# A change to a kernel

A Trainium2 kernel in Tile. Each change is traced through the code before it is run; then its result is given, and at the end why.

## The inputs

From the reference program:

~~~python
D_MODEL = 1024
BATCH = 1
SEQ = 512
DEPTH = 2
GRID_W = 64
CTX_LEN = 256
D_MIX = D_MODEL
BRANCH_W = D_MIX // 2
A_HEADS = 8
A_QK = BRANCH_W // (2 * A_HEADS)
A_V = 2 * A_QK
CONV_W = 3
C_HEADS = 8
C_HEAD_DIM = BRANCH_W // C_HEADS
NA_KH = 8
NA_KW = 16
D_GROUPS = 8
D_GROUP_W = BRANCH_W // D_GROUPS
Q_BLOCK = 128
ROPE_BASE = 10000.0
EPS = 1e-6
N_EVEN = (DEPTH + 1) // 2
N_ODD = DEPTH // 2
EVEN_IN = 8 * BRANCH_W
ODD_IN = 6 * BRANCH_W
DEPTH_2 = 1
SSD_HEADS = 8
SSD_HEAD_DIM = 64
SSD_D = SSD_HEADS * SSD_HEAD_DIM
SSD_GROUPS = 2
SSD_STATE = 128
SSD_CONV = 4
SSD_CHUNK = 128
SSD_CONV_DIM = SSD_D + 2 * SSD_GROUPS * SSD_STATE
SSD_COLS = SSD_D + SSD_CONV_DIM + SSD_HEADS
RWKV_HEADS = 8
RWKV_HEAD_DIM = 64
RWKV_D = RWKV_HEADS * RWKV_HEAD_DIM
DECAY_LORA = 64
AAA_LORA = 64
GATE_LORA = 128
RWKV_COLS = 3 * RWKV_D + DECAY_LORA + AAA_LORA + GATE_LORA
RWKV_GN_EPS = 64e-5
D_MIX_2 = SSD_D + RWKV_D
D_IN = SSD_COLS + RWKV_COLS
D_FF = 2816
FFN_CONV = 3
NORM_EPS = 1e-6
def setup_inputs(seed=0):
    out = dict(first_inputs(seed))
    for name, value in second_inputs(seed + 1).items():
        if name != "x":
            out[name + "_2"] = value
    return out
def setup_inputs(seed=0):
    import zlib
    import numpy as np
    out = dict(_drawn_inputs(seed))
    spreads = {}
    factors = {'lam_a': 8.0,
     'rpb_c': 6.343,
     'ssd_conv_b_2': 3.525,
     'ssd_d_2': 3.027,
     'rwkv_w2_2': 8.0,
     'rwkv_a0_2': 4.118,
     'rwkv_k_k_2': 3.667,
     'rwkv_k_a_2': 2.803,
     'rwkv_ln_w_2': 3.634,
     'rwkv_ln_b_2': 8.0,
     'ffn_conv_b_2': 3.793}
    for name, (base, spread) in spreads.items():
        noise = np.random.default_rng([zlib.crc32(name.encode()), seed]).standard_normal(out[name].shape)
        drawn = base * np.exp(spread * noise) if base else spread * noise
        out[name] = __import__('jax').numpy.asarray(drawn.astype(out[name].dtype))
    for name, factor in factors.items():
        out[name] = (out[name] * factor).astype(out[name].dtype)
    return out
~~~

## The kernel

This version passes the check below. Parts that the changes do not touch are left out, as marked.

~~~python
import math
import numpy as np
import concourse.bass as bass
import concourse.tile as tile
from concourse import mybir
F32 = mybir.dt.float32
F32R = mybir.dt.float32r
BF16 = mybir.dt.bfloat16
AF = mybir.ActivationFunctionType
ALU = mybir.AluOpType
AX = mybir.AxisListType
PSUM = bass.MemoryType.PSUM
P = 128
T = 512
L = 256
TA = T + L
EPS = 1e-6
PV = {}
_n = 0
for _name, _w in (
    ("npre0", 8), ("bmod0", 16), ("bmod1", 16), ("npre1", 8), ("pmix", 8), ("pffn", 8), ("subln", 1), ("conv", 12),
    ("scw", 32), ("scb", 8), ("snorm", 4), ("sd", 4), ("mu", 14), ("w0", 4), ("a0", 4),
# ... lines 23 to 26 left out
NPV = _n
def f32(ap):
    return ap.bitcast(F32)
def chain(gens):
    for g in gens:
        yield from g
def drain(g):
    for _ in g:
        pass
def mix(a, b):
    for t in a:
        yield t
        u = next(b, None)
        if u is not None:
            yield u
    yield from b
def weave(main, fill, all=True):
    left = 0.0
    for need in main:
        if callable(need):
            while not need():
                t = next(fill)
                left -= t[0] if isinstance(t, tuple) else t
            continue
        left += need
        while left > 0:
            t = next(fill, None)
            if t is None:
                left = 0.0
            else:
                left -= t[0] if isinstance(t, tuple) else t
    if all:
        drain(fill)
class Sched:
    def __init__(self):
        self.now = 0.0
    def until(self, t):
        return 0.0, max(0.0, t - self.now)
    def run(self, lanes, fill, ratio=0.0):
        owed, cur, ready, free = 0.0, None, {g: self.now for g in lanes}, self.now
        def step(g):
            t = next(g, None)
            if t is not None:
                pe, t = t if isinstance(t, tuple) else (0.0, t) if callable(t) else (t, 0.0)
                self.now += pe
                t = (pe, t if t is None or callable(t) else self.now + t)
            return t
        def can(r):
            return r() if callable(r) else r <= self.now
# ... lines 76 to 97 left out
class Part:
    def __init__(self, hi, lo, make=None):
        self.hl, self.make = (hi, lo), make
    def get(self):
        if self.make is not None:
            g, self.make = self.make, None
            drain(g)
        return self.hl
class Kern:
    q0, q1, q2, q3 = 4.2, 3.0, 0.8, 4.0
    l1, l2, lp, gs, gt, gz = 1.8, 0.6, 0.75, 0.9, 2.0, 2.0
    def __init__(self, tc, I, O, dbg):
        self.tc, self.nc, self.I, self.O, self.D = tc, tc.nc, I, O, dbg or {}
    def dbg(self, name, ap):
        if name in self.D:
            self.nc.sync.dma_start(self.D[name], ap)
    def wchunk(self, src, to=None):
        nc = self.nc
        raw = self.wp.tile([P, 1024], F32, name="wraw", bufs=2)
        nc.sync.dma_start(raw[:], src)
        hi, lo = to or (self.wp.tile([P, 1024], F32R, name="w" + s, bufs=2) for s in ("hi", "lo"))
        nc.scalar.copy(hi[:], raw[:])
        nc.vector.tensor_tensor(lo[:], raw[:], f32(hi[:]), op=ALU.subtract)
        return hi, lo
# ... lines 122 to 136 left out
    def part(self):
        return [self.ch.tile([P, 8, 256], F32R, name="ch", bufs=8) for _ in range(2)]
    def split(self, hi, lo, src):
        self.nc.scalar.copy(hi, src)
        self.nc.vector.tensor_tensor(lo, src, f32(hi), op=ALU.subtract)
    def setup(self, cp):
        nc, I = self.nc, self.I
        c = cp.tile([P, 8, 2], F32, name="c")
        nc.scalar.dma_start(c[:], I["cT"])
        self.pv = cp.tile([P, NPV], F32, name="pv")
        nc.scalar.dma_start(self.pv[:], I["pv"])
        self.idn = cp.tile([P, P], F32, name="idn")
        nc.scalar.dma_start(self.idn[:], I["idn"])
        self.sel = cp.tile([P, 2], F32, name="sel")
        nc.scalar.dma_start(self.sel[:], I["sel"])
        self.eps = cp.tile([P, 1], F32, name="eps")
        nc.vector.memset(self.eps[:], EPS)
        self.mhalf = cp.tile([P, 16], F32, name="mhalf")
        nc.vector.memset(self.mhalf[:], -0.5)
        self.bones = cp.tile([P, P], F32, name="bones")
# ... lines 157 to 159 left out
        one = cp.tile([P, 1], F32, name="one")
        nc.vector.memset(one[:], 1.0)
        self.ones = one[:].to_broadcast([P, P])
        th = cp.tile([P, 8, 2], F32, name="cth")
        nc.scalar.activation(th[:], c[:], AF.Tanh, scale=0.5)
        nc.vector.tensor_scalar(th[:], th[:], 0.5, 0.5, op0=ALU.mult, op1=ALU.add)
        self.sc = cp.tile([P, 8, 32], F32, name="silc")
        nc.vector.memset(self.sc[:], 0.0)
        nc.vector.tensor_tensor(self.sc[:, :, 0:2], th[:], c[:], op=ALU.mult)
    def pvc(self, name, j=0):
        o = PV[name] + j
        return self.pv[:, o:o + 1]
    def mod_row(self, l, g, bank, sp, raws, nraw):
        nc = self.nc
        row = sp("row")
        for m in range(2):
            acc = bank()
            for kk in range(2):
                raw = raws.tile([P, 1024], F32, name="wraw", bufs=nraw)
# ... lines 179 to 187 left out
    def rows(sp):
        return lambda name: sp.tile([P, 512], F32, name=name, bufs=2 if name == "gb" else 1)
    def mod_cols(self, l, vec, bank, sp, raws, nraw=2, halves=(0, 1)):
# ... lines 191 to 211 left out
    def gates(self, l, Gs, bank, sp, raws, nraw):
        nc = self.nc
        for h in range(2):
            for row in self.mod_row(l, 4 + h, bank, sp, raws, nraw):
                if isinstance(row, float):
                    yield row
            bm = sp("gb")
            nc.sync.dma_start(bm[:], self.I["bmod"][l:l + 1, 2048 + h * 512:2560 + h * 512].partition_broadcast(P))
            npo = sp("gb")
            nc.sync.dma_start(npo[:], self.I["npost"][l:l + 1, h * 512:(h + 1) * 512].partition_broadcast(P))
            for s, G in enumerate(Gs):
                pt = bank()
                nc.tensor.matmul(pt[:], self.sel[:, s:s + 1].to_broadcast([P, P]), row[:], start=True, stop=True)
                cs = slice(h * 512, (h + 1) * 512)
                nc.vector.tensor_tensor(G[:, cs], pt[:], bm[:], op=ALU.add)
                nc.vector.tensor_tensor(G[:, cs], G[:, cs], npo[:], op=ALU.mult)
                yield 0.9
    def rstd(self, sp, x, junk):
        nc = self.nc
        r = sp.tile([P, 1], F32, name="rstd", bufs=8)
        nc.scalar.activation(junk, x, AF.Square, scale=1.0 / 32, accum_out=r[:])
        nc.gpsimd.tensor_tensor(r[:], r[:], self.eps[:], op=ALU.add)
        nc.gpsimd.tensor_tensor(r[:], r[:], self.mhalf[:, 0:1], op=ALU.pow)
        return r
    def rsqrt_bc(self, sp, t, src, n, scale, add=None, least=None):
        nc = self.nc
        nc.vector.transpose(t[:, 0:n], src)
        r = sp.tile([P, 16], F32, name="rq", bufs=2)
        m = n // 32
        v = t[:, 0:n:32]
        if least is None:
            nc.vector.tensor_scalar(r[:, 0:m], v, scale, add, op0=ALU.mult, op1=ALU.add)
        else:
            nc.vector.tensor_scalar(r[:, 0:m], v, least, None, op0=ALU.max)
        nc.gpsimd.tensor_tensor(r[:, 0:m], r[:, 0:m], self.mhalf[:, 0:m], op=ALU.pow)
        nc.vector.transpose(t[:, 0:n].rearrange("p (m k) -> p m k", k=32), r[:, 0:m].unsqueeze(2).to_broadcast([P, m, 32]))
    def norm(self, x, y, sp):
        nc = self.nc
        r = self.rstd(sp, x, y)
        nc.scalar.activation(y, x, AF.Copy, scale=r[:])
    def norm_T(self, xs, tmp, bank, hl, scale, bias, j2s=range(4)):
        nc = self.nc
        hi, lo = hl
        for j2 in j2s:
            pt = bank()
            if bias is not None:
                uu = tmp()
            for jj in range(2):
                for i in range(2):
                    j = j2 * 2 + jj
                    nc.tensor.transpose(pt[:, jj * 256 + i * P:jj * 256 + (i + 1) * P], xs[:, i, j * P:(j + 1) * P], self.idn[:])
            for jj in range(2):
                j = j2 * 2 + jj
                src = pt[:, jj * 256:(jj + 1) * 256]
                if bias is None:
                    nc.scalar.activation(hi[:, j, :], src, AF.Copy, scale=scale(j))
                    nc.vector.scalar_tensor_tensor(lo[:, j, :], src, scale(j), f32(hi[:, j, :]), op0=ALU.mult, op1=ALU.subtract)
                else:
                    u = uu[:, jj * 256:(jj + 1) * 256]
                    nc.scalar.activation(hi[:, j, :], src, AF.Identity, scale=scale(j), bias=bias(j))
                    if j % 4 == 3:
                        nc.scalar.activation(u, src, AF.Identity, scale=scale(j), bias=bias(j))
                    else:
                        nc.vector.tensor_scalar(u, src, scale(j), bias(j), op0=ALU.mult, op1=ALU.add)
                    (nc.vector if j % 4 == 1 else nc.gpsimd).tensor_tensor(lo[:, j, :], u, f32(hi[:, j, :]), op=ALU.subtract)
            yield 0.45
    def out_proj(self, src, ks, tiles, pos, lhs, sp, done, last=4, extra=None):
        mm = self.nc.tensor.matmul
        def step(n, k, w, i, po):
            a, b = lhs(i, k)
            for h in range(2):
                cs = slice(h * 512, (h + 1) * 512)
                mm(po[:, cs], a, w[0][:, cs], start=(n == 0), stop=False)
                mm(po[:, cs], a, w[1][:, cs], start=False, stop=False)
                mm(po[:, cs], b, w[0][:, cs], start=False, stop=(n == len(ks) - 1))
        m = len(ks) - last
        for n in range(m):
            w = self.wchunk(src[ks[n]])
            for i, po in zip(tiles, pos):
                step(n, ks[n], w, i, po)
            yield 1.3 * len(tiles)
        ws, run = [], []
        for k in ks[m:]:
            if sp is None:
                t = self.ch.tile([P, 2, 1024], F32R, name="ch", bufs=8)
            else:
                t = sp.tile([P, 2, 1024], F32R, name="wl", bufs=last)
            ws.append(self.wchunk(src[k], (t[:, 0], t[:, 1])))
        for i, po in zip(tiles, pos):
            for n in range(last):
                step(m + n, ks[m + n], ws[n], i, po)
                yield 1.3
                if n and extra is not None:
                    extra(i)
            run.append(done(i, po))
            next(run[-1])
            if len(run) > 1:
                drain(run[-2])
            next(run[-1])
        drain(run[-1])
    def resid(self, sp, po, G, x, out):
        nc = self.nc
        t = sp.tile([P, 1024], F32, name="rt", bufs=3)
        r = self.rstd(sp, po[:], t[:])
        yield
        nc.vector.scalar_tensor_tensor(t[:], po[:], r[:], G, op0=ALU.mult, op1=ALU.mult)
        nc.vector.tensor_tensor(out, t[:], x, op=ALU.add)
        yield
    def xs_tile(self):
        return self.ch.tile([P, 2, 1024], F32, name="ch", bufs=8)
    def next_part(self, xs, scale, bias):
        def make():
            part.hl = self.part()
            yield from self.norm_T(xs, self.tr[0], self.tr[1], part.hl, scale, bias)
        part = Part(None, None, make())
        return part
    def early(self, pp, sp, xn, when):
        t = []
        def bank():
            if not t:
                t.append(pp.tile([P, 1024], F32, name="po"))
            t.append(None)
            return t[0][:, len(t) % 2 * 512:len(t) % 2 * 512 + 512]
        def extra(i):
            if i in when:
                self.tr = (lambda: sp.tile([P, 1024], F32, name="rt", bufs=3), bank)
                for _ in range(2):
                    next(xn[when[i]].make, None)
        return extra
    def layer0(self):
        tc, nc, I = self.tc, self.nc, self.I
        mm = nc.tensor.matmul
        cp = self.cp
        V_, S_, G_ = nc.vector, nc.scalar, nc.gpsimd
        nlam = cp.tile([P, 1], F32, name="nlam")
        lam_init = 0.8 - 0.6 * math.exp(-0.3 * 0)
        sub = cp.tile([P, 1], F32, name="sub")
        V_.tensor_scalar(sub[:], self.pvc("subln"), (1.0 - lam_init) * 0.5, None, op0=ALU.mult)
        vec0 = cp.tile([P, 2, 16], F32, name="vec0")
        vec1 = cp.tile([P, 2, 16], F32, name="vec1")
        self.vec1 = vec1
        xn = [Part(*self.part()) for _ in range(3)]
        xa = self.ch.tile([P, 4, 1024], F32, name="m16", bufs=1)
        xb = self.ch.tile([P, 2, 1024], F32, name="m8", bufs=1)
        xs = (xa[:, 0:2], xa[:, 2:4], xb)
        def trans(p, tmp, bank, j2s):
            s = p // 2
            return self.norm_T(xs[p], tmp, bank, xn[p].hl, lambda j: vec0[:, 0, j * 2 + s:j * 2 + s + 1],
                               lambda j: vec0[:, 1, j * 2 + s:j * 2 + s + 1], j2s)
        with tc.tile_pool(name="n0", bufs=1) as sp, tc.tile_pool(name="n0p", bufs=6, space=PSUM, reuse_waits="tile") as ps:
            bank = lambda: ps.tile([P, 512], F32, name="mm")
            for i in range(6):
                x = sp.tile([P, 1024], F32, name="x", bufs=6)
                nc.sync.dma_start(x[:], I["x"][i * P:(i + 1) * P] if i < 4 else I["ctx"][(i - 4) * P:(i - 3) * P])
                self.norm(x[:], xs[i // 2][:, i % 2], sp)
            for hf in range(2):
                drain(self.mod_cols(0, vec0, bank, self.rows(sp), sp, 12, (hf,)))
                if hf == 0:
                    for p in range(3):
                        drain(trans(p, lambda: sp.tile([P, 512], F32, name="nu", bufs=3), bank, (0, 1)))
            lam = sp.tile([P, 4, 32], F32, name="lam")
            S_.dma_start(lam[:], I["lam"].partition_broadcast(P))
            lp = sp.tile([P, 2, 32], F32, name="lp")
            ls = sp.tile([P, 2], F32, name="ls")
# ... lines 376 to 381 left out
        ap_ = tc.alloc_tile_pool(name="att0", bufs=1, reuse_waits="tile")
        scp = tc.alloc_tile_pool(name="sc0", bufs=2, space=PSUM, reuse_waits="tile")
        mp = tc.alloc_tile_pool(name="mm0", bufs=2, space=PSUM, reuse_waits="tile")
        avp = tc.alloc_tile_pool(name="av0", bufs=1, space=PSUM, reuse_waits="tile")
        sbank = lambda: scp.tile([P, 1024], F32, name="s")
        for p in range(3):
            xn[p].make = trans(p, lambda: ap_.tile([P, TA], F32, name="p1", bufs=2), sbank, (2, 3))
        rope = ap_.tile([P, 2, T], F32, name="rope")
        S_.dma_start(rope[:], I["rope"])
        scale = 32 ** -0.5
        def t3(name, n=TA, dt=F32, bufs=1):
            return ap_.tile([P, n], dt, name=name, bufs=bufs)
        def proj(ch):
            px = mp.tile([P, 512], F32, name="mm")
            pc = mp.tile([P, 512], F32, name="mm")
            yield from self.dense((I["wie"][ch], [(px[:, 0:256], xn[0]), (px[:, 256:512], xn[1]), (pc[:, 0:L], xn[2])]))
            return px, pc[:, 0:L]
        def qkproj(ch, order):
# ... lines 400 to 415 left out
            for h in range(2):
                s = ap_.tile([P, 2, TA], F32R, name="st" + order, bufs=4)
# ... lines 418 to 424 left out
        def gate(ch, g):
            px, pc = yield from proj(ch)
            S_.activation(g[:, 0:T], px[:], AF.Tanh, scale=0.5)
            S_.activation(g[:, T:], pc, AF.Tanh, scale=0.5)
            V_.scalar_tensor_tensor(g[:, 0:T], g[:, 0:T], 1.0, px[:], op0=ALU.add, op1=ALU.mult)
            V_.scalar_tensor_tensor(g[:, T:], g[:, T:], 1.0, pc, op0=ALU.add, op1=ALU.mult)
        units = {}
        now = []
        def att_proj(j):
            yield lambda: j < 2 or j - 1 in now
            Q = yield from qkproj(4 * j, "hhll")
            K = yield from qkproj(4 * j + 1, "hlhl")
# ... lines 437 to 440 left out
            vg = self.ch.tile([P, 2, 1024], F32, name="ch", bufs=8)
            V = vg[:, 0, 0:TA].rearrange("p (i c) -> p i c", c=P)
            g = vg[:, 1, 0:TA]
            yield from gate(4 * j + 3, g)
            for i0, n in ((0, 4), (4, 2)):
                pt = mp.tile([P, 512], F32, name="mm")
# ... lines 447 to 451 left out
        def scores(j, part, qi, h):
            Q, K = units[j][0:2]
            qt, w = (qi, TA) if part == 0 else (4 + qi, L)
            nm = ap_.tile([P, 2], F32, name="nm", bufs=4)
            sm = ap_.tile([P, 2], F32, name="sm", bufs=4)
            p = []
            for m in range(2):
# ... lines 459 to 466 left out
                pm = ap_.tile([P, TA], F32, name="p%d" % m, bufs=1 + m)
# ... lines 468 to 474 left out
        def transposes(pp, at, i0, n, eng):
            pt = avp.tile([P, 512], F32, name="tr")
            for i in range(n):
                nc.tensor.transpose(pt[:, i * P:(i + 1) * P], pp[:, (i0 + i) * P:(i0 + i + 1) * P], self.idn[:])
            eng(at[:, i0:i0 + n, :], pt[:, 0:n * P])
        def av(j, part, qi, AT, ov):
            V = units[j][2]
            n, k0 = (6, 0) if part == 0 else (2, 4)
            for i in range(n):
                for h in range(2):
                    mm(ov[h * 64:(h + 1) * 64, qi * P:(qi + 1) * P], V[:, k0 + i, h * 64:(h + 1) * 64],
                       AT[h][:, i, :], start=(i == 0), stop=(i == n - 1))
        def post(j, part, ov):
            g = units[j][3]
            c0, n = (0, T) if part == 0 else (T, L)
            sq = t3("sq", T)
            S_.activation(sq[:, 0:n], ov[:, 0:n], AF.Square)
            yield
            pm = avp.tile([P, 512], F32, name="tr")
            mm(pm[:, 0:n], self.bones[:], sq[:, 0:n], start=True, stop=True)
            self.rsqrt_bc(ap_, sq, pm[:, 0:n], n, 1.0 / 64, add=EPS)
            V_.scalar_tensor_tensor(sq[:, 0:n], ov[:, 0:n], sub[:], sq[:, 0:n], op0=ALU.mult, op1=ALU.mult)
            G_.tensor_tensor(mx[:, j, :] if part == 0 else mc[:, j, :], sq[:, 0:n], g[:, c0:c0 + n], op=ALU.mult)
        def att():
# ... lines 499 to 501 left out
            def ahead(n):
                nonlocal nxt, t
                if n < len(steps):
                    st = steps[n]
                    if st[1:] == (0, 0, 0):
                        yield lambda: st[0] in units
                        now.append(st[0])
                    nxt = scores(*st)
                    yield 0.22 if st[1] else 0.64
                    t = clk.now + (self.q1 if st[1] else self.q0)
            yield from ahead(0)
            for n, (j, part, qi, h) in enumerate(steps):
                yield clk.until(t)
                p = nxt
                at = ap_.tile([P, 6, P], F32, name="at", bufs=2)
# ... lines 517 to 520 left out
                for f in late:
                    yield clk.until(f[1])
                    next(f[0], None)
                late = []
                if part == 0:
# ... lines 526 to 530 left out
                if h:
                    yield clk.until(t0)
                    if qi == 0:
                        ov = avp.tile([P, 512], F32, name="av")
# ... lines 535 to 537 left out
                    if qi == 3 - 2 * part:
                        f = post(j, part, ov)
                        next(f)
                        late.append((f, clk.now + 1.2))
            for f in late:
                yield clk.until(f[1])
                next(f[0], None)
        def conv(j):
            px, pc = yield from proj(16 + 4 * j)
# ... lines 547 to 569 left out
        clk = Sched()
        drain(att_proj(0))
        mx = self.ch.tile([P, 8, T], F32, name="m16", bufs=1)
        mc = self.ch.tile([P, 8, L], F32, name="m8", bufs=1)
        mod = self.mod_cols(1, vec1, sbank, self.rows(ap_), self.wp)
        fill = [att_proj(1), conv(0), att_proj(2), conv(1), att_proj(3)]
        clk.run([att()], chain(fill + [mix(chain([conv(2), conv(3)]), mod)]))
        self.dbg("mx0", mx[:])
        self.dbg("mc0", mc[:])
# ... lines 579 to 581 left out
    def out0(self, mx, mc):
        tc, nc, I = self.tc, self.nc, self.I
        vec1 = self.vec1
        with tc.tile_pool(name="o0", bufs=1, reuse_waits="tile") as sp:
            Gs = [sp.tile([P, 1024], F32, name="G%d" % s) for s in range(2)]
            ks = (0, 1, 2, 4, 5, 6, 7, 3)
            mh = [None] * 3
            for p in (2, 0, 1):
                mh[p] = self.part()
                for j in ks:
                    self.split(mh[p][0][:, j], mh[p][1][:, j], mx[:, j, p * 256:(p + 1) * 256] if p < 2 else mc[:, j])
            x1 = self.ch.tile([P, 4, 1024], F32, name="m16", bufs=1)
            xn = [None] * 3
            xs = [None] * 3
            def lhs(i, k):
                return [t[:, k, (i % 2) * P:(i % 2 + 1) * P] for t in mh[i // 2]]
            def done(i, po):
                p, s = i // 2, 0 if i < 4 else 1
                x = sp.tile([P, 1024], F32, name="xr", bufs=3)
                nc.sync.dma_start(x[:], I["x"][i * P:(i + 1) * P] if i < 4 else I["ctx"][(i - 4) * P:(i - 3) * P])
                o = x1[:, i] if i < 4 else x[:]
                yield from self.resid(sp, po, Gs[s][:], x[:], o)
                if xs[p] is None:
                    xs[p] = self.xs_tile() if p < 2 else self.ch.tile([P, 2, 1024], F32, name="m8", bufs=1)
                self.norm(o, xs[p][:, i % 2], sp)
                if i % 2:
                    xn[p] = self.next_part(xs[p], lambda j: vec1[:, 0, j * 2 + s:j * 2 + s + 1],
                                           lambda j: vec1[:, 1, j * 2 + s:j * 2 + s + 1])
            with tc.tile_pool(name="o0q", bufs=4, space=PSUM, reuse_waits="tile") as ps, \
                    tc.tile_pool(name="o0p", bufs=2, space=PSUM, reuse_waits="tile") as pp:
                pos = [pp.tile([P, 1024], F32, name="po") for _ in range(2)]
                weave(self.out_proj(I["wout"][0], ks, (4, 5), pos, lhs, sp, done), self.gates(0, Gs, lambda: ps.tile([P, 512], F32, name="mm"), self.rows(sp), sp, 5))
            with tc.tile_pool(name="o0r", bufs=4, space=PSUM, reuse_waits="tile") as pp:
                pos = [pp.tile([P, 1024], F32, name="po") for _ in range(4)]
                drain(self.out_proj(I["wout"][0], ks, range(4), pos, lhs, sp, done, extra=self.early(pp, sp, xn, {2: 2, 3: 0})))
            self.dbg("x1", x1[:])
        return x1, xn
    WS = (0, 64, 192, 256)
    def layer1(self, xn, mx):
        tc, nc, I = self.tc, self.nc, self.I
        mm = nc.tensor.matmul
        V_, S_, G_ = nc.vector, nc.scalar, nc.gpsimd
        sp = tc.alloc_tile_pool(name="att1", bufs=1, reuse_waits="tile")
        scp = tc.alloc_tile_pool(name="sc1", bufs=3, space=PSUM, reuse_waits="tile")
        mp = tc.alloc_tile_pool(name="mm1", bufs=3, space=PSUM, reuse_waits="tile")
        avp = tc.alloc_tile_pool(name="av1", bufs=1, space=PSUM, reuse_waits="tile")
        cd = sp.tile([P, 256], F32, name="cd")
        nc.sync.dma_start(cd[:], I["dftd"])
        def t3(name, n=TA, dt=F32, bufs=1):
            return sp.tile([P, n], dt, name=name, bufs=bufs)
        def job(ch, ctx):
            px = mp.tile([P, 512], F32, name="mm")
            outs = [(px[:, 0:256], xn[0]), (px[:, 256:512], xn[1])]
            pc = None
            if ctx:
                pc = mp.tile([P, 512], F32, name="mm")
                outs = [(pc[:, 0:L], xn[2])] + outs
            return (I["wio"][ch], outs), (px, pc)
        ahead = {}
        def proj(ch, ctx):
            if ch in ahead:
                return ahead[ch]
            jb, res = job(ch, ctx)
            yield from self.dense(jb)
            return res
        def colmaj(ap):
            return ap.rearrange("p (c r) -> p r c", r=8)
        def rowmaj(ap):
            return ap.rearrange("p (r c) -> p r c", c=64)
        def gate(ch, name):
            px, _ = yield from proj(ch, False)
            g = t3(name, T, bufs=2)
            S_.activation(g[:], px[:], AF.Tanh, scale=0.5)
            V_.scalar_tensor_tensor(g[:], g[:], 1.0, px[:], op0=ALU.add, op1=ALU.mult)
            return g
        units = {}
        now = []
        def att_proj(j):
# ... lines 660 to 664 left out
            Q = [sp.tile([P, T], F32R, name="qs", bufs=4) for _ in range(2)]
# ... lines 666 to 675 left out
            K = []
            for h in range(2):
                hs = slice(h * 64, (h + 1) * 64)
                for src in (kh, kl):
                    k = sp.tile([P, TA], F32R, name="ks", bufs=8)
# ... lines 681 to 688 left out
            V = sp.tile([P, 9, P], F32, name="V", bufs=2)
            starts = [64 * i for i in range(7)] + [T, T + P]
            for i0 in (0, 4, 8):
                n = min(4, 9 - i0)
                pt = avp.tile([P, 512], F32, name="tr")
# ... lines 694 to 699 left out
        bias = self.ch.tile([P, 4, 2, 256], F32, name="m8", bufs=1)
        def load_bias(n):
            if n < 16:
                nc.sync.dma_start(bias[:, n % 4], I["rpb"][n // 4][:, n % 4 * 2:n % 4 * 2 + 2])
        def scores(j, qt, h):
            Q, K = units[j][0:2]
            ws = self.WS[qt]
            s = scp.tile([P, 512], F32, name="s")
# ... lines 708 to 712 left out
            nm = sp.tile([P, 2], F32, name="nm", bufs=4)
            V_.tensor_reduce(nm[:, 0:1], s[:], axis=AX.X, op=ALU.max, negate=True)
            p = sp.tile([P, T], F32, name="p", bufs=2)
# ... lines 716 to 719 left out
        def transposes(p, h):
            pt = avp.tile([P, 512], F32, name="tr")
            for i in range(4):
                nc.tensor.transpose(pt[:, i * P:(i + 1) * P], p[:, i * P:(i + 1) * P], self.idn[:])
            at = sp.tile([P, 4, P], F32, name="at", bufs=2)
            (S_.copy if h == 0 else V_.tensor_copy)(at[:], pt[:])
            return at
        def av(j, qt, AT, ov):
            V = units[j][2]
            ws = self.WS[qt]
            vi = (ws // 64, ws // 64 + 2, 7, 8)
            for i in range(4):
                for h in range(2):
                    mm(ov[h * 64:(h + 1) * 64, qt * P:(qt + 1) * P], V[:, vi[i], h * 64:(h + 1) * 64],
                       AT[h][:, i, :], start=(i == 0), stop=(i == 3))
        def att():
            steps = [(j, qt, h) for j in range(4) for qt in range(4) for h in range(2)]
            ats, ov, nxt, t = [], None, None, 0.0
            def ahead(n):
                nonlocal nxt, t
                if n < len(steps):
                    st = steps[n]
                    if st[1:] == (0, 0):
                        yield lambda: st[0] in units
                        now.append(st[0])
                    if st[2]:
                        load_bias(n // 2 + 3)
                    nxt = scores(*st)
                    yield 0.43
                    t = clk.now + self.q3
# ... lines 750 to 752 left out
            for n, (j, qt, h) in enumerate(steps):
# ... lines 754 to 758 left out
                if h:
                    yield clk.until(t0)
                    if qt == 0:
                        ov = avp.tile([P, 512], F32, name="av")
# ... lines 763 to 768 left out
        def fourier(j):
# ... lines 770 to 773 left out
            pq = sp.tile([P, 4, 256], F32, name="pq", bufs=1)
            for t2 in range(2):
                pt = mp.tile([P, 512], F32, name="mm")
# ... lines 777 to 781 left out
            y = mp.tile([P, 512], F32, name="mm")
# ... lines 783 to 788 left out
        self.tr = (lambda: t3("p", T, bufs=2), lambda: scp.tile([P, 512], F32, name="s"))
        jobs = [job(c, True) for c in (1, 2)]
        for ch, (_, r) in zip((1, 2), jobs):
            ahead[ch] = r
        drain(self.dense(*[jb for jb, _ in jobs]))
        cn = self.ch.tile([P, 4, T], F32, name="ch", bufs=8)
        sn = self.ch.tile([P, 4, T], F32, name="ch", bufs=8)
        nc.sync.dma_start(cn[:], I["dftn"][0])
        nc.sync.dma_start(sn[:], I["dftn"][1])
        drain(att_proj(0))
        G = []
        def gate1():
            g, r = (self.ch.tile([P, 4, 512], F32, name="ch", bufs=8) for _ in range(2))
            G.append(g[:, 0:2].rearrange("p a c -> p (a c)"))
            n = [0, 1, 2, 0, 1, 2]
            yield from self.gates(1, G, lambda: mp.tile([P, 512], F32, name="mm"),
                                  lambda name: r[:, 3 if name == "row" else n.pop()], self.wp, 2)
        fill = [att_proj(1), fourier(0), att_proj(2), fourier(1), att_proj(3), fourier(2)]
        clk.run([att()], chain(fill + [mix(fourier(3), gate1())]))
        self.dbg("mx1", mx[:])
        for p in (avp, mp, scp, sp):
            p.release()
        return G[0]
    def out_stage(self, tag, xin, xout, mx, lhs, wsrc, G, scale):
        tc, nc = self.tc, self.nc
        with tc.tile_pool(name="o" + tag, bufs=1, reuse_waits="tile") as sp:
            if callable(G):
                Gt = sp.tile([P, 1024], F32, name="G")[:]
                G(Gt)
            else:
                Gt = sp.tile([P, 1024], F32, name="G")[:]
                nc.scalar.copy(Gt, G)
            ks = (0, 1, 2, 4, 5, 6, 7, 3)
            if mx is not None:
                mh = [self.part() for _ in range(2)]
                for p in range(2):
                    for j in ks:
                        self.split(mh[p][0][:, j], mh[p][1][:, j], mx[:, j, p * 256:(p + 1) * 256])
                lhs = lambda i, k: [t[:, k, (i % 2) * P:(i % 2 + 1) * P] for t in mh[i // 2]]
            xn, xs = [], [None] * 2
            def done(i, po):
                p = i // 2
                o = xout(i, sp)
                yield from self.resid(sp, po, Gt, xin(i, sp), o)
                if xs[p] is None:
                    xs[p] = self.xs_tile()
                self.norm(o, xs[p][:, i % 2], sp)
                if i % 2:
                    xn.append(self.next_part(xs[p], scale, None))
                if self.spill is not None:
                    nc.sync.dma_start(self.spill[i * P:(i + 1) * P, :], o)
            with tc.tile_pool(name="p" + tag, bufs=4, space=PSUM, reuse_waits="tile") as pp:
                pos = [pp.tile([P, 1024], F32, name="po") for _ in range(4)]
                drain(self.out_proj(wsrc, ks, range(4), pos, lhs, sp, done, extra=self.early(pp, sp, xn, {3: 0})))
        return xn
    def mixer2(self, xn):
        tc, nc, I = self.tc, self.nc, self.I
        mm = nc.tensor.matmul
        V_, S_, G_ = nc.vector, nc.scalar, nc.gpsimd
        ch = self.ch
        sp = tc.alloc_tile_pool(name="m2", bufs=1, reuse_waits="tile")
        mp = tc.alloc_tile_pool(name="m2m", bufs=2, space=PSUM, reuse_waits="tile")
        wps = tc.alloc_tile_pool(name="m2w", bufs=4, space=PSUM, reuse_waits="tile")
        nps = tc.alloc_tile_pool(name="m2n", bufs=2, space=PSUM, reuse_waits="tile")
        def bank():
            return wps.tile([P, 512], F32, name="w")
        def b8():
            return sp.tile([P, 4, T], F32, name="b8", bufs=4)
        def c8(dt=F32):
            return ch.tile([P, 4, T], dt, name="ch", bufs=8)
        def as_t(ap):
            return ap.rearrange("p (t c) -> p t c", c=P)
        def hij(ap):
            return ap.rearrange("p (h i k) -> p h i k", h=2, k=64)
        def ihk(ap):
            return ap.rearrange("p (i h k) -> p h i k", h=2, k=64)
        def tp(out, src, n=P):
            nc.tensor.transpose(out, src, self.idn[0:n, 0:n])
        def load(name, shape):
            t = sp.tile(list(shape), F32, name="c_" + name)
            nc.sync.dma_start(t[:], I[name])
            return t
        def job(c):
            px = mp.tile([P, 512], F32, name="mm")
            return (I["wi2"][c], [(px[:, 0:256], xn[0]), (px[:, 256:512], xn[1])]), px
        ahead = {}
        def proj(c):
            if c in ahead:
                return ahead[c]
            jb, px = job(c)
            yield from self.dense(jb)
            return px
        def vec(name, n, src, a, b=None):
            t = sp.tile([P, n], F32, name=name)
            o = PV[src]
            V_.tensor_scalar(t[:], self.pv[:, o:o + n], a, b, op0=ALU.mult, op1=ALU.add if b is not None else ALU.bypass)
            return t
        wl = load("lora", (P, T))
        u3 = load("u3", (P, 384))
        tmask = load("tmask", (P, 32))
        first = load("first", (P, 1))
        cum = load("cum", (P, P))
        mk = load("mk", (P, P))
# ... lines 892 to 897 left out
        dtb = sp.tile([P, 2, 8], F32, name="dtb")
        nc.sync.dma_start(dtb[:], I["dtb"].partition_broadcast(P))
        negA = sp.tile([P, 8], F32, name="negA")
        S_.activation(negA[:], dtb[:, 1], AF.Exp)
        V_.tensor_scalar(negA[:], negA[:], -1.0, None, op0=ALU.mult)
        glo = sp.tile([P, T], F32, name="glo")
        ePC = sp.tile([P, 4, 8], F32, name="ePC")
        AR = sp.tile([P, 4, 4, 2, P], F32, name="AR")
        lw, bv, zg = b8(), b8(), b8()
        bt, kt, Bh, Kh = c8(), c8(), c8(), c8()
        AW = ch.tile([P, 8, 4, P], F32, name="m16", bufs=1)
        Vt = ch.tile([P, 4, T], F32, name="m8", bufs=1)
        MT = Bh[:].rearrange("p j (c k) -> p j c k", k=64)
        N = Kh[:].rearrange("p j (c k) -> p j c k", k=64)
        H = Vt
        Sf = AW[:].rearrange("p (j b) i c -> p j (b i c)", b=2)[:, :, 0:512]
        S = Sf.rearrange("p j (c k) -> p j c k", k=64)
        sx = tc.alloc_tile_pool(name="m2x", bufs=1, reuse_waits="tile")
        sab = tc.alloc_tile_pool(name="m2ab", bufs=1, reuse_waits="tile")
        AC = sab.tile([P, 32, 32], F32, name="AC")
        AC2 = sab.tile([P, 32, 32], F32, name="AC2")
        spa = tc.alloc_tile_pool(name="m2a", bufs=1, reuse_waits="tile")
        def shifted(c, out):
            px = yield from proj(c)
            S_.activation(out, px[:], AF.Copy, scale=omu[:, c:c + 1])
            V_.scalar_tensor_tensor(out[:, 1:T], px[:, 0:T - 1], self.pvc("mu", c), out[:, 1:T], op0=ALU.mult, op1=ALU.add)
        rkv_ = {}
        def rkv(j):
            t = spa.tile([P, 3, T], F32, name="rkv", bufs=2)
            rkv_[j] = t
            for i in range(3):
                yield from shifted(2 + 3 * j + i, t[:, i])
        w0b = sx.tile([P, T], F32, name="en")
        nc.sync.dma_start(w0b[:], I["w0"].partition_broadcast(P))
        lo = sab.tile([P, T], F32, name="lo")
        self.tr = (spa, bank)
        jobs = [job(c) for c in range(2)]
        for c in range(2):
            ahead[c] = jobs[c][1]
        drain(self.dense(*[jb for jb, _ in jobs]))
        drain(shifted(0, lo[:]))
        S_.activation(lo[0:64, :], lo[0:64, :], AF.Tanh)
        def glod():
            yield from shifted(1, glo[:])
            S_.activation(glo[:], glo[:], AF.Tanh, scale=0.5)
            V_.tensor_scalar(glo[:], glo[:], 0.5, 0.5, op0=ALU.mult, op1=ALU.add)
        def decay():
            yield 2.6
            for tt in range(4):
                pw = bank()
                mm(pw[:], lo[0:64, tt * P:(tt + 1) * P], wl[0:64, :], start=True, stop=True)
                V_.tensor_tensor(lw[:, tt], pw[:], w0b[:], op=ALU.add)
                S_.activation(lw[:, tt], lw[:, tt], AF.Tanh, scale=0.5)
                c = -0.5 * math.exp(-0.5)
                V_.tensor_scalar(lw[:, tt], lw[:, tt], c, c, op0=ALU.mult, op1=ALU.add)
                yield 1.0
        def tok(src, out):
            pt = bank()
            for i in range(4):
                tp(pt[:, i * P:(i + 1) * P], src[:, i * P:(i + 1) * P])
            out(pt)
        def e1(j):
            rm, km, vm = (rkv_[j][:, i] for i in range(3))
            ec = spa.tile([P, 4, 3, P], F32, name="ec")
            e0, e_1, e2 = (ec[:, :, i, :] for i in range(3))
            en, sq, kk, th = (sx.tile([P, T], F32, name=n) for n in ("en", "sq", "kk", "th"))
# ... lines 964 to 1016 left out
            def ab(hh, v):
                u4 = slice(j * 8 + hh, j * 8 + 8, 2)
                S_.copy(AC[:, u4, :], v[:, :, 0:32])
                V_.tensor_copy(AC2[:, u4, :], v[:, :, 32:64])
                for q in (1, 3):
                    qs = slice(q * 32, (q + 1) * 32)
                    S_.copy(AC[qs, u4, :], v[qs, :, 32:64])
# ... lines 1024 to 1029 left out
            ak = sx.tile([P, 2, 4, 64], F32, name="kk")
# ... lines 1031 to 1044 left out
        def zd(c):
            px = yield from proj(14 + c)
            S_.activation(zg[:, c], px[:], AF.Tanh, scale=0.5)
            V_.scalar_tensor_tensor(zg[:, c], zg[:, c], 1.0, px[:], op0=ALU.add, op1=ALU.mult)
        class Z:
            pass
        def xbc(c):
            px = yield from proj(18 + c)
            w = lambda d: hcw[:, c * 4 + 3 - d:c * 4 + 4 - d]
            y = sx.tile([P, T], F32, name=("en", "sq")[c % 2])
            th = sx.tile([P, T], F32, name=("kk", "th")[c % 2])
# ... lines 1056 to 1065 left out
        def dtd():
            px = yield from proj(26)
            sm = sp.tile([P, 384], F32, name="c_u3")
# ... lines 1069 to 1071 left out
            dr = sx.tile([P, T], F32, name="sq")
            S_.copy(dr[0:32, :], px[0:32, :])
            pt = mp.tile([P, 512], F32, name="mm")
            for i in range(4):
                tp(pt[:, i * 32:(i + 1) * 32], dr[0:32, i * P:(i + 1) * P], 32)
            def bc4(ap):
                return ap.unsqueeze(1).to_broadcast([P, 4, 8])
# ... lines 1079 to 1092 left out
        def dtsum():
            at, acs, tot, dec, dt = Z.at, Z.acs, Z.tot, Z.dec, Z.dt
            pt = mp.tile([P, 512], F32, name="mm")
# ... lines 1096 to 1105 left out
        def ssd_prep():
# ... lines 1107 to 1109 left out
            Bt, st_ = ([sx.tile([P, T], F32, name=n) for n in ns] for ns in (("en", "sq"), ("kk", "th")))
# ... lines 1111 to 1113 left out
            for c in range(4):
                pt = mp.tile([P, 512], F32, name="mm")
# ... lines 1116 to 1119 left out
            for g in range(2):
                pt = mp.tile([P, 512], F32, name="mm")
# ... lines 1122 to 1125 left out
                pt = mp.tile([P, 512], F32, name="mm")
# ... lines 1127 to 1131 left out
            for c in range(3):
                xd = spc.tile([P, T], F32, name="xd", bufs=2)
                G_.tensor_tensor(xd[:].rearrange("p (h k) -> p h k", k=64), X4[c],
                                 dec[:, c].unsqueeze(2).to_broadcast([P, 8, 64]), op=ALU.mult)
                pt = mp.tile([P, 512], F32, name="mm")
# ... lines 1137 to 1141 left out
                else:
                    t = spc.tile([P, T], F32, name="xd", bufs=2)
# ... lines 1144 to 1149 left out
        def ssd_front(h):
            bc, at, acs = Z.bc, Z.at, Z.acs
            pa = mp.tile([P, 512], F32, name="mm")
            for c in range(4):
                mm(pa[:, c * P:(c + 1) * P], at[:, c, h:h + 1].to_broadcast([P, P]), cum[:], start=True, stop=True)
            ea = spc.tile([P, T], F32, name="ea", bufs=4)
            S_.activation(ea[:], pa[:], AF.Exp)
            D = spc.tile([P, T], F32, name="D", bufs=4)
# ... lines 1158 to 1164 left out
        def ssd_heads():
# ... lines 1166 to 1168 left out
            for j in range(4):
# ... lines 1170 to 1175 left out
                py = nps.tile([P, 512], F32, name="n")
# ... lines 1177 to 1190 left out
        def ssd_norm(j):
            xs = Z.xs
            pm = nps.tile([P, 512], F32, name="n")
            for jj in (j - 1, j):
                q = spc.tile([P, T], F32, name="xd", bufs=2)
# ... lines 1196 to 1198 left out
            q = spc.tile([P, T], F32, name="xd", bufs=2)
# ... lines 1200 to 1206 left out
        def inverse():
            nonlocal wps, nps, spc, xt, g2, cen
            spa.release()
            spb = tc.alloc_tile_pool(name="m2b", bufs=1, reuse_waits="tile")
            X = spb.tile([P, 32, 32], F32, name="X")
            V_.transpose(X[:], AC[:].rearrange("p u t -> p t u"))
            R = spb.tile([P, 32, 32], F32, name="R")
            V_.tensor_copy(R[:], X[:])
            V_.memset(R[:].rearrange("p t s -> p (t s)")[:, 0:1024:33], 1.0)
            tmp = spb.tile([P, 240], F32, name="tmp")
# ... lines 1217 to 1223 left out
            TT = sab.tile([P, 32, 32], F32, name="AC")
            V_.transpose(TT[:], R[:])
            TN = spb.tile([P, 32, 32], F32, name="X")
            V_.transpose(TN[:], R[:].rearrange("p t s -> p s t"))
            Zt = spb.tile([P, 32, 32], F32, name="R")
            xt = AR[:].rearrange("p j i b c -> p (j i) b c")[:, :, 0, :].rearrange("p g (h k) -> p g h k", k=64)
            def ghk(ap):
                return ap.rearrange("p (g h) k -> p g h k", h=2)
# ... lines 1232 to 1260 left out
            wps = tc.alloc_tile_pool(name="m2v", bufs=5, space=PSUM, reuse_waits="tile")
            nps = tc.alloc_tile_pool(name="m2n2", bufs=1, space=PSUM, reuse_waits="tile")
            spc = tc.alloc_tile_pool(name="m2c", bufs=1, reuse_waits="tile")
            g2 = spc.tile([P, T], F32, name="g2")
            nc.sync.dma_start(g2[:], I["g2"])
            cen = spc.tile([P, P], F32, name="cen")
            V_.scalar_tensor_tensor(cen[:], self.bones[:], -1.0 / 64, self.idn[:], op0=ALU.mult, op1=ALU.add)
        spc = xt = g2 = cen = None
        def bank2():
            return wps.tile([P, 512], F32, name="v")
        past, out = [], []
        def flush():
            if len(past) == 4:
                if not rhl:
                    rhl.extend((c8(F32R), c8(F32R)))
                while out:
                    j = out.pop(0)
                    self.split(rhl[0][:, j], rhl[1][:, j], H[:, j])
        def pair(j):
# ... lines 1280 to 1291 left out
            dg = spc.tile([P, T], F32, name="dg").rearrange("p (c k) -> p c k", k=64)
# ... lines 1293 to 1311 left out
            def first(rs, i, hh, hs):
                h = 2 * j + hh
                B, K, V = (as_t(t[:, j])[rs, i, hs] for t in (Bh, Kh, Vt))
                return (AW[rs, h, i, 0:64], B), (B, AW[rs, h, i, 64:128]), (K, V)
            def second(rs, i, hh, hs):
                h = 2 * j + hh
                b, k = rb[rs, hh, i, :], rk[rs, hh, i, :]
                return (AW[rs, h, i, 0:64], b), (AW[rs, h, i, 64:128], b), (as_t(Vt[:, j])[rs, i, hs], k)
# ... lines 1320 to 1371 left out
        for p in (spc, sx, nps, wps, mp, sp):
            p.release()
        def lhs(i, k):
            return [t[:, k % 4, i * P:(i + 1) * P] for t in (shl if k < 4 else rhl)]
        return lhs
    def ffn(self, xn, x3):
        tc, nc, I = self.tc, self.nc, self.I
        V_, S_, G_ = nc.vector, nc.scalar, nc.gpsimd
        with tc.tile_pool(name="ffn", bufs=1, reuse_waits="tile") as sp:
            fs = []
            for i in range(6):
                if i < 2:
                    fs.append([self.ch.tile([P, 4, T], F32R, name="ch", bufs=8) for _ in range(2)])
                else:
                    n = 4 if i < 5 else 2
                    fs.append([sp.tile([P, n, T], F32R, name="f%d%s" % (i, s)) for s in "hl"])
            hw = sp.tile([P, 176], F32, name="hw")
            V_.tensor_scalar(hw[:], self.pv[:, PV["fcw"]:PV["fcw"] + 176], 0.5, None, op0=ALU.mult)
            with tc.tile_pool(name="ftr", bufs=2, space=PSUM, reuse_waits="tile") as trp, \
                    tc.tile_pool(name="fup", bufs=4, space=PSUM, reuse_waits="tile") as mp:
                self.tr = (sp, lambda: trp.tile([P, 512], F32, name="tr"))
                def job(c):
                    px = mp.tile([P, 512], F32, name="mm")
                    return (I["wup"][c], [(px[:, 0:256], xn[0]), (px[:, 256:512], xn[1])]), px
                for j in range(22):
# ... lines 1397 to 1400 left out
                    for s in range(2):
# ... lines 1402 to 1407 left out
                        y = sp.tile([P, T], F32, name="u%d" % s, bufs=2)
# ... lines 1409 to 1414 left out
                    th = sp.tile([P, T], F32, name="th", bufs=2)
# ... lines 1416 to 1420 left out
            with tc.tile_pool(name="fdn", bufs=4, space=PSUM, reuse_waits="tile") as pp:
                G = sp.tile([P, 1024], F32, name="G")
                nc.sync.dma_start(G[:], I["npost2"][1:2].partition_broadcast(P))
                pos = [pp.tile([P, 1024], F32, name="po") for _ in range(4)]
                def lhs(i, k):
                    return [t[:, k % 4, i * P:(i + 1) * P] for t in fs[k // 4]]
                def done(i, po):
                    yield from self.resid(sp, po, G[:], x3[:, i], x3[:, i])
                    nc.sync.dma_start(self.O["out"][i * P:(i + 1) * P, :], x3[:, i])
                drain(self.out_proj(I["wdn"], range(22), range(4), pos, lhs, None, done))
def build(tc, I, O, dbg=None, upto=99):
    k = Kern(tc, I, O, dbg)
    with tc.tile_pool(name="const", bufs=1) as k.cp, tc.tile_pool(name="wp", bufs=1) as k.wp, \
            tc.tile_pool(name="ch", bufs=1) as k.ch, \
            tc.tile_pool(name="dr", bufs=1, space=bass.MemoryType.DRAM) as dp, \
            tc.manual_schedule(engines={mybir.EngineType.PE}):
        k.setup(k.cp)
        spill = dp.tile([T, 1024], F32, name="x2")
        k.spill = None
        if upto <= 2 or "only2" not in k.D:
# ... lines 1441 to 1446 left out
            with tc.tile_pool(name="mx1", bufs=1, reuse_waits="tile") as mp:
                mx1 = mp.tile([P, 8, T], F32, name="mx1")
# ... lines 1449 to 1456 left out
        else:
            with tc.tile_pool(name="tst", bufs=1) as tp, tc.tile_pool(name="tsp", bufs=2, space=PSUM) as ps:
                xn2 = []
                for p in range(2):
                    xs = k.xs_tile()
                    for i in range(2):
                        x = tp.tile([P, 1024], F32, name="tx", bufs=2)
# ... lines 1464 to 1472 left out
        x3 = k.ch.tile([P, 4, 1024], F32, name="m16", bufs=1)
        def x2(i, sp):
            t = sp.tile([P, 1024], F32, name="xr", bufs=4)
            tc.nc.sync.dma_start(t[:], spill[i * P:(i + 1) * P, :])
            return t[:]
# ... lines 1478 to 1481 left out
def _cols(w, order):
    K = w.shape[0]
    out = np.empty((len(order), P, K), np.float32)
    for i, ix in enumerate(order):
        out[i] = w[:, ix].reshape(K // P, P, P).transpose(1, 0, 2).reshape(P, K)
    return out
def layout(inp):
# ... lines 1489 to 1512 left out
    pos = np.where((i < 16)[:, None], (t // 64)[None], (t % 64)[None]).astype(np.float64)
    ang = pos * inv[:, None]
    sgn = np.where((i % 16) < 8, -1.0, 1.0)[:, None]
    d["rope"] = np.tile(np.stack([np.cos(ang), np.sin(ang) * sgn], 1), (4, 1, 1)).astype(np.float32)
# ... lines 1517 to 1580 left out
    def put(name, a):
        a = np.asarray(a, np.float32)
        pv[:, PV[name]:PV[name] + a.shape[1]] = a
# ... lines 1584 to 1590 left out
    put("subln", np.tile(g["subln_a"][0], 2)[:, None])
# ... lines 1592 to 1611 left out
def kernel(**inputs):
    import concourse.bacc as bacc
    from concourse.bass_utils import run_bass_kernel_spmd
    arrays = layout(inputs)
    nc = bacc.Bacc("TRN2", target_bir_lowering=False, num_devices=1)
    I = {n: nc.dram_tensor("in_" + n, a.shape, F32, kind="ExternalInput").ap() for n, a in arrays.items()}
    O = {"out": nc.dram_tensor("out_0", (T, 1024), F32, kind="ExternalOutput").ap()}
    with tile.TileContext(nc, schedule_with_timeline_sim=True) as tc:
        build(tc, I, O)
    r = run_bass_kernel_spmd(nc, [{"in_" + n: a for n, a in arrays.items()}], core_ids=[0])
    return r.results[0]["out_0"].reshape(1, T, 1024)
~~~

## The check

Each version is built for the chip and then run in the instruction-level simulator with its race detector on. The run must end, and the outputs must be finite and agree with the reference within bounds. A version can fail by a data race, a semaphore race, a deadlock, NaN or inf, wrong values, a read of memory that it has not written, or a refusal by the build. The simulator fills memory that was never written with NaN and refuses most reads of bytes that still belong to an earlier tile. Tile gives a tile its slot at its first write; tiles of one tag take their slots in the order in which the code first writes them, while other ready work may be reordered; a deadlock over slots is found when the kernel is built.

## Change 1, to the kernel above

~~~diff
--- before.py
+++ after.py
@@ -301,12 +301,12 @@
             for n in range(last):
                 step(m + n, ks[m + n], ws[n], i, po)
                 yield 1.3
-                if n and extra is not None:
-                    extra(i)
+                if extra is not None:
+                    extra(i, n)
+            if run:
+                drain(run[-1])
             run.append(done(i, po))
             next(run[-1])
-            if len(run) > 1:
-                drain(run[-2])
             next(run[-1])
         drain(run[-1])
     def resid(self, sp, po, G, x, out):
@@ -325,18 +325,23 @@
             yield from self.norm_T(xs, self.tr[0], self.tr[1], part.hl, scale, bias)
         part = Part(None, None, make())
         return part
-    def early(self, pp, sp, xn, when):
+    def early(self, pp, sp, xn, parts, first):
         t = []
         def bank():
             if not t:
                 t.append(pp.tile([P, 1024], F32, name="po"))
             t.append(None)
             return t[0][:, len(t) % 2 * 512:len(t) % 2 * 512 + 512]
-        def extra(i):
-            if i in when:
+        def steps():
+            for p in parts:
                 self.tr = (lambda: sp.tile([P, 1024], F32, name="rt", bufs=3), bank)
-                for _ in range(2):
-                    next(xn[when[i]].make, None)
+                yield from xn[p].make
+        run = steps()
+        def extra(i, n):
+            if (i, n) == (3, 3):
+                drain(run)
+            elif (i, n) >= first:
+                next(run, None)
         return extra
     def layer0(self):
         tc, nc, I = self.tc, self.nc, self.I
@@ -613,7 +618,7 @@
                 weave(self.out_proj(I["wout"][0], ks, (4, 5), pos, lhs, sp, done), self.gates(0, Gs, lambda: ps.tile([P, 512], F32, name="mm"), self.rows(sp), sp, 5))
             with tc.tile_pool(name="o0r", bufs=4, space=PSUM, reuse_waits="tile") as pp:
                 pos = [pp.tile([P, 1024], F32, name="po") for _ in range(4)]
-                drain(self.out_proj(I["wout"][0], ks, range(4), pos, lhs, sp, done, extra=self.early(pp, sp, xn, {2: 2, 3: 0})))
+                drain(self.out_proj(I["wout"][0], ks, range(4), pos, lhs, sp, done, extra=self.early(pp, sp, xn, (2, 0), (2, 0))))
             self.dbg("x1", x1[:])
         return x1, xn
     WS = (0, 64, 192, 256)
@@ -839,7 +844,7 @@
                     nc.sync.dma_start(self.spill[i * P:(i + 1) * P, :], o)
             with tc.tile_pool(name="p" + tag, bufs=4, space=PSUM, reuse_waits="tile") as pp:
                 pos = [pp.tile([P, 1024], F32, name="po") for _ in range(4)]
-                drain(self.out_proj(wsrc, ks, range(4), pos, lhs, sp, done, extra=self.early(pp, sp, xn, {3: 0})))
+                drain(self.out_proj(wsrc, ks, range(4), pos, lhs, sp, done, extra=self.early(pp, sp, xn, (0,), (3, 1))))
         return xn
     def mixer2(self, xn):
         tc, nc, I = self.tc, self.nc, self.I
~~~

### Trace

**Step 1. The hunks.**
- `out_proj`: `extra` gets `(i, n)` and is also called at n = 0. `drain(run[-1])` of the previous tile moves ahead of `done(i, po)`, so a tile's norm comes before the next tile's `resid`. Touches tags "rt", "rstd", "xr", "ch", "m8".
- `early`: `when` becomes `parts, first`. One generator `steps()` walks the parts, one `norm_T` quarter per call, and is drained at (3, 3). Touches the fifth "po" tile (two banks), "rt", and two "ch" tiles per part.
- `out0`: `(2, 0), (2, 0)`, that is parts 2 and 0 from tile 2, n = 0.
- `out_stage`: `(0,), (3, 1)`.

**Step 2. The done generators.** `resid` has two bare `yield`s and `done` has none beyond them. First `next`: the tile's `x` and the rstd. Second `next`: `scalar_tensor_tensor` and the add. Final drain: norm and, for odd i, `next_part`. By hand:
- i = 0: `run` is empty, so `if run:` skips the drain; done(0) runs twice.
- i = 1: done(0) is drained (norm of tile 0), then done(1) runs twice.
- i = 2: done(1) is drained, so `xn[0]` is set; then done(2) runs twice.
- i = 3: done(2) is drained; done(3) runs twice and the last line drains it.

No generator is advanced past its end by a bare `next`. The norm of tile i reads `o`, written by the add in the second `next`, already traced. Every tile is drained once.

**Step 3. The calls to `extra` in out0.** `last=4`, so n is 0..3. `norm_T` yields once per j2, four times. Does `steps()` reach a part that does not exist yet?
- (0, n) and (1, n) are less than (2, 0), so nothing happens.
- (2, 0): `self.tr` is set; `xn[2].make` starts, `part.hl = self.part()`, j2 = 0. `xn[2]` was set when done(5) was drained in the preceding `weave`.
- (2, 1), (2, 2), (2, 3): j2 = 1, 2, 3.
- (3, 0): part 2 ends and p = 0 starts with j2 = 0. `xn[0]` was set after tile 2's inner loop.
- (3, 1), (3, 2): j2 = 1, 2. (3, 3): `drain(run)` does j2 = 3 and ends.

All 8 j of both parts are written. A later `get` drains an exhausted generator and returns `hl`. The old code, with six `next`s per part, also finished four quarters, so the same data reaches layer1. Part 1 stays lazy and takes the `self.tr` that `layer1` sets. No missing part here.

**Step 4. out_stage.** first = (3, 1): `xn[0]` was appended by done(1), drained at i = 2. (3, 1) does j2 = 0, (3, 2) j2 = 1, (3, 3) j2 = 2 and 3. Complete. Part 1 comes later through its own `make`.

**Step 5. The fifth "po" tile.** Four bufs of 1024 fp32 are 4 × 2 banks = 8 banks. All four `pos` are first written in the n = 0 trip of the streaming loop (m = 4 in out0), so the fifth comes after them. At (2, 0) it needs one slot: `pos[0]`. Its readers are the Square and the `scalar_tensor_tensor` of done(0), both traced at the end of i = 0. Could the transposes, in PE's fixed order, wait on something behind them on PE? done(0) needs PE only up to the i = 0 matmuls, which lie ahead. In out_stage the first call is still at (3, 1). No cycle closes.

**Step 6. Halves of that tile.** `len(t) % 2` gives 0, 1, 0, 1 over calls, so columns 0–511 and 512–1023, one 2 KiB bank each. The third call writes half 0 again, and its readers (ACT, DVE) were traced two quarters earlier; Tile orders that write after the reads. The transposes fall inside the open accumulation of `pos[2]` or `pos[3]`. The Trainium skill's PSUM page says a first matmul clears written-bits only for its own bank and quadrants; these are other banks, so the sums survive.

**Step 7. "ch" slots, 8 bufs, in out0.** Order of first writes: mh[2], mh[0], mh[1] (6 tiles), xs[0] at the norm of tile 0 (7), xn[2] hi and lo (8, 9), xn[0] hi and lo (10, 11), xs[1] at the norm of tile 2 (12). The old order was the same: xn[2] at (2, 1), xn[0] at (3, 1), xs[1] after tile 3's loop. The 9th and 10th take mh[2]'s two slots, whose readers are tiles 4 and 5 of the first `out_proj`. The 11th, at (3, 0), takes one of mh[0], last read at (1, 3) on PE, earlier than (3, 0). The 12th takes the other. mh[1], read up to (3, 3), is never needed. Closed by count.

**Step 8. "rt", 3 bufs.** Sequence: done(0).t, done(1).t, four `uu` at (2, 0..3), done(2).t, four `uu` at (3, 0..3), done(3).t. Each t is released by the add in the second `next`, which now directly follows the first; each `uu` by the subtraction in its own quarter. A `uu` at (3, 0) may wait on an older `uu` or on done(2), which needs PE only up to (2, 3). A later transpose on the same half waits for that `uu`'s writer, still on work ahead in PE order.

**Step 9. Does (3, 0) wait backwards?** Its transposes read xs[0], written by the norms of tiles 0 and 1. Those need done(1), hence PE through (1, 3) and the residual load. xs[2] at (2, 0) came from tiles 4 and 5. Waits only point back; it may stall PE, nothing more.

**Step 10. The other callers.** The `weave` with tiles (4, 5) passes no `extra`. The yields of `out_proj` keep their number and place, so `gates` has written `G` at the same trace points before done(4)'s second `next`. There `o` is the "xr" tile, read by the norm, now drained before done(5); 3 bufs hold both. ffn has no `extra`; its drain only emits the store of `x3[:, i]` after the add. Neither is disturbed.

**Step 11. Names and late binding.** `run` in `early` is a closure apart from the list in `out_proj`. `s` in the `next_part` lambdas is local to each `done` frame, so part 2 uses s = 1 and part 0 uses s = 0. No operand changes engine or memory. `dense` is left out; it meets exhausted parts exactly as before.

**Step 12. Weighing.** Nothing fails in the trace. The riskiest new access is the transpose at (2, 0) into `pos[0]`'s slot, closed by done(0)'s two consecutive `next(run[-1])` at i = 0. Next is xn[0].lo at (3, 0), closed by mh[0]'s last read at (1, 3). The forecast is a pass, with some residue for slot scheduling in unprinted parts.

Verdict before the run: it passes the check (chance of passing: 91 in 100).

### Result

The version passed the check.

## Why change 1 passed

A near version read memory that it had not written, or went out of bounds:

~~~text
RuntimeError: Attempt to read data for sbuf tensor ch_8911 (id: 907) accessed memory that's potentially conflicting with
  - ch_6111 (line 797, 
~~~

From that version to this one:

~~~diff
--- before.py
+++ after.py
@@ -339,5 +339,7 @@
         run = steps()
         def extra(i, n):
-            if (i, n) >= first:
+            if (i, n) == (3, 3):
+                drain(run)
+            elif (i, n) >= first:
                 next(run, None)
         return extra
~~~

The easiest place to break is part 0 in `out_stage`. With `first` at `(3, 1)`, three of tile 3's four calls to `extra` act, but `norm_T` has four quarters, j2 = 0 to 3. `if (i, n) == (3, 3): drain(run)` emits both j2 = 2 and j2 = 3 there, so all eight j of `hl` are written.

The near version advanced once per call and stopped after j2 = 2. The `get` method seems to cover the rest with `drain(g)`, but `steps()` holds the generator through `yield from xn[p].make`. Once `out_proj` ends, nothing printed keeps `run` alive. Python then closes it and, with it, `make`, so the later drain yields nothing (likely; the message does not show this). The columns j = 6 and 7 stay unwritten, and a read of them meets the slot's earlier tile. That fits the message: `ch_8911` read over bytes of `ch_6111`, the latter likely `cn` of `layer1`.

In `out0` the near version's eight calls covered all eight quarters, so closing was harmless there. The rule that each quarter must be emitted before its wrapper dies comes from the code; the refused read comes from the message.

On a chip. No chip run of this version is shown, and a pass in the simulator leaves that open.

The trace in hindsight. The forecast was right. Step 4 decided it: three calls, with the drain supplying the fourth quarter. It did not see that an undrained wrapper would close `make`, a risk the drain removes.

Step 6 is false in "The transposes fall inside the open accumulation of `pos[2]` or `pos[3]`": at (3, 3) tile 3's `stop=(n == len(ks) - 1)` matmuls are already issued, so neither is open for the quarters emitted there, one in `out0` and two in `out_stage`. The bank conclusion stands.

Step 7 counts "ch" slots for `out0` alone; the result settles `out_stage`, since a deadlock over slots is found when the kernel is built. Step 11's remark on `dense` rests on left-out lines.

To carry over. When a generator that fills a buffer is advanced through a `yield from` wrapper, count the wrapper's calls against the quarters at every call site, and check that it is drained before it goes out of scope, since a later drain of the inner generator may then do nothing.
